# A change to a kernel

A Trainium2 kernel in raw Bass. Each change is traced through the code before it is run; then its result is given, and at the end why.

## The inputs

From the reference program:

~~~python
D_MODEL = 1024
BATCH = 1
SEQ = 256
DEPTH = 1
D_MIX = D_MODEL
RWKV_WIDTH = D_MIX // 2
RWKV_HEAD_DIM = 64
RWKV_HEADS = RWKV_WIDTH // RWKV_HEAD_DIM
DECAY_LORA = 64
ICLR_LORA = 64
GATE_LORA = 128
GLA_V_WIDTH = D_MIX - RWKV_WIDTH
GLA_HEADS = 4
GLA_DV = GLA_V_WIDTH // GLA_HEADS
GLA_DK = GLA_DV // 2
GLA_K_WIDTH = GLA_HEADS * GLA_DK
GLA_GATE_LORA = 16
GLA_TAU = 16.0
GLA_CHUNK = 16
N_GROUPS = 4
EXPERTS_PER_GROUP = 8
N_EXPERTS = N_GROUPS * EXPERTS_PER_GROUP
TOP_K = 2
D_EXPERT = 512
MOE_BLOCK = 128
RMS_EPS = 1e-6
RWKV_GN_EPS = 64e-5
RWKV_SPLITS = (RWKV_WIDTH, RWKV_WIDTH, RWKV_WIDTH, DECAY_LORA, DECAY_LORA, ICLR_LORA, ICLR_LORA, GATE_LORA)
GLA_SPLITS = (GLA_K_WIDTH, GLA_K_WIDTH, GLA_V_WIDTH, GLA_GATE_LORA, GLA_GATE_LORA, GLA_V_WIDTH)
RWKV_COLS = sum(RWKV_SPLITS)
D_IN_PROJ = RWKV_COLS + sum(GLA_SPLITS)
DEPTH_2 = 2
N_EVEN = (DEPTH_2 + 1) // 2
N_ODD = DEPTH_2 // 2
Q_BLOCK = 128
EPS = 1e-6
SB_HEADS = 8
SB_HEAD_DIM = 64
MLA_HEADS = 8
def setup_inputs(seed=0):
    out = dict(first_inputs(seed))
    for name, value in second_inputs(seed + 1).items():
        if name != "x":
            out[name + "_2"] = value
    return out
def setup_inputs(seed=0):
    import zlib
    import numpy as np
    out = dict(_drawn_inputs(seed))
    spreads = {}
    factors = {'rw_ln_b': 4.122,
     'moe_b_coarse': 3.5,
     'moe_b_fine': 3.016,
     'att_q_latent_norm_2': 5.425,
     'att_kv_latent_norm_2': 3.754,
     'att_q_norm_2': 3.385,
     'att_k_norm_2': 4.162,
     'ssm_norm_2': 42.958,
     'ssm_a_re_2': 200.0,
     'dffn_norm_2': 5.68,
     'moe_norm_2': 4.348,
     'ssm_a_im_2': 2.9,
     'ssm_log_dt_2': 2.913,
     'ssm_b_re_2': 2.863,
     'ssm_b_im_2': 3.255,
     'ssm_c_re_2': 2.995,
     'ssm_c_im_2': 2.827}
    for name, (base, spread) in spreads.items():
        noise = np.random.default_rng([zlib.crc32(name.encode()), seed]).standard_normal(out[name].shape)
        drawn = base * np.exp(spread * noise) if base else spread * noise
        out[name] = jnp.asarray(drawn.astype(out[name].dtype))
    for name, factor in factors.items():
        out[name] = (out[name] * factor).astype(out[name].dtype)
    return out
~~~

## The kernel

This version passes the check below. Parts that the changes do not touch are left out, as marked.

~~~python
from contextlib import ExitStack
import numpy as np
import concourse.bass as bass
from concourse import mybir
F32 = mybir.dt.float32
ALU = mybir.AluOpType
ACT = mybir.ActivationFunctionType
AXX = mybir.AxisListType.X
P = 128
T = 256
TT = T // P
D = 1024
KT = D // P
CH = 64
NCH = T // CH
HD = 64
NH = 8
HP = NH // 2
NLEV = 6
DIRS = 2
W = NH * HD
EXPM = float(np.exp(np.float32(-0.5)))
EPS = 1e-6
GN_EPS = 64e-5
RW_COLS = 1920
GL_Q = RW_COLS
GL_V = GL_Q + 512
GL_GATE = GL_V + 512
GL_OG = GL_GATE + 32
AT_V = 1024
AT_CQ = 1536
AT_KR = AT_CQ + 256 + 128
MR, MN, MQK = 32, 64, 96
N_E1, F1 = 32, 512
N_E2, F2 = 8, 3584
FC = 512
NFC = F2 // FC
CAP = P
HALF = CAP // 2
PAR = {}
# ... lines 41 to 46 left out
NPAR = _n
ROW = {}
# ... lines 49 to 53 left out
NROW = _n
def constants():
# ... lines 56 to 71 left out
    k["reset"] = np.concatenate([np.tile(t % CH != 0, (P, 1)), np.tile(t % CH != CH - 1, (P, 1))], 1)
    k["iota"] = np.tile(np.arange(CAP), (P, 1))
# ... lines 74 to 84 left out
CONST_COLS = {n: a.shape[1] for n, a in constants().items()}
# ... lines 86 to 90 left out
NCONST = _n
class Ring:
    def __init__(self, banks, filled, emptied, stages):
        self.banks, self.filled, self.emptied = banks, filled, emptied
        self.at, n = {}, 0
        for name, count in stages:
            self.at[name] = n
            n += count
        self.total = n
    def bank(self, n):
        return self.banks[n % 4]
    def claim(self, pe, n):
        if n >= 4:
            pe.wait_ge(self.emptied, n - 3)
        return self.banks[n % 4]
    def take(self, eng, n):
        eng.wait_ge(self.filled, n + 1)
        return self.banks[n % 4]
    def landed(self, eng, n):
        eng.wait_ge(self.emptied, n + 1)
class Own:
    def __init__(self, eng, sem):
        self.eng, self.sem, self.n = eng, sem, 0
    def __call__(self, ins):
        ins.then_inc(self.sem, 1)
        self.n += 1
        return self.n
    def settle(self):
        if self.n:
            self.eng.wait_ge(self.sem, self.n)
def block_kernel(nc, a, out):
    ctx = ExitStack()
    with ctx:
        def sb(name, shape, dt=F32, stack=None):
            return (stack or ctx).enter_context(nc.sbuf_tensor(name, shape, dt))
        def sem(name):
            return ctx.enter_context(nc.semaphore(name))
# ... lines 128 to 135 left out
        def pcol(name, i=0, n=1):
            o = PAR[name][0] + i
            return par[:, o:o + n]
        def row(name):
            o, n = ROW[name]
            return rows[:, o:o + n]
        def cst(name, i=0, n=None):
            o, m = C0[name]
            n = m if n is None else n
            return con[:, o + i * n:o + i * n + n]
        ident = cst("ident")
        psum = [ctx.enter_context(nc.psum_tensor(f"ps{i}", [P, 512], F32)) for i in range(8)]
# ... lines 148 to 183 left out
        AR = sb("AR", [P, 4, TT, 2, P], stack=rw)
        BK = sb("BK", [P, 2, 4, T], stack=rw)
        BKh = sb("BKh", [P, 2, 4, T], stack=rw)
        BKt = sb("BKt", [P, 2, W], stack=rw)
        AM = sb("AM", [P, NH, P], stack=rw)
        LN = sb("LN", [P, NH, 2, P], stack=rw)
        MQ = sb("MQ", [P, NH, 2, P], stack=rw)
        L1 = sb("L1", [P, NH, P], stack=rw)
        X = sca[:, 0, :].rearrange("p (h c) -> p h c", h=NH)
        XT = sca[:, 1, :].rearrange("p (h c) -> p h c", h=NH)
        WM = sca[:, 2, :].rearrange("p (h c) -> p h c", h=NH)
        TAM = L1
        Rf = sb("Rf", [P, TT, 4, P], stack=rw)
        GT = sb("GT", [P, NCH, 4, HD], stack=rw)
        Hc = sb("Hc", [P, NCH, 4, HD], stack=rw)
        S = sb("S", [P, NCH, 4, HD], stack=rw)
# ... lines 200 to 249 left out
        over = sb("over", [P, 1], mybir.dt.int32, stack=ffn)
        sel = sb("sel", [P, 2, TT, CAP], stack=ffn)
        selT = sb("selT", [CAP, T], stack=ffn)
        xgT = sb("xgT", [P, 2, KT, CAP], stack=ffn)
        sgx = sb("sgx", [CAP, FC], stack=ffn)
        hsb = sb("hsb", [CAP, FC], stack=ffn)
        hTs = sb("hTs", [P, 4, CAP], stack=ffn)
        yacc = sb("yacc", [CAP, D], stack=ffn)
        ffn.close()
# ... lines 259 to 298 left out
        route_known = sem("route_known")
        gu_read = sem("gu_read")
        down_read = sem("down_read")
        s5_arg = sem("s5_arg")
        s5_val = sem("s5_val")
        s5_mat = sem("s5_mat")
        s5_h = sem("s5_h")
        y_sum = sem("y_sum")
        y_gelu = sem("y_gelu")
        glu_sig = sem("glu_sig")
        out_ready = sem("out_ready")
        out_done = sem("out_done")
        inv_items = 4 + 4 + 2 + (NLEV - 1) * 2 + (NLEV - 2) * 2 + (NLEV - 1) * 2 + 4
        V = Ring(psum[0:4], v_filled, v_emptied, [
            ("ln1", 4), ("gl_z", 2)]
            + [(f"gl{d}_{n}", c) for d in range(DIRS) for n, c in (("q", 2), ("h", 2), ("y", 2))]
            + [("rw_p", 8), ("kk", 2)]
            + [(f"rw{d}_{n}", c) for d in range(DIRS) for n, c in (("t0", inv_items), ("t1", inv_items), ("s", 2), ("y", 2))]
            + [("bonus", 1), ("gate", 2), ("mixT", 4), ("wout", 4), ("ln2", 4), ("route1", 1), ("rank1", 1),
               ("att", 4), ("lat", 2), ("q_up", 4), ("kv_up", 4), ("heads", 3 * NH), ("wout2", 4),
               ("dffn", 4), ("ffn", 4 * NFC), ("ssm", 4), ("u", 2), ("s5", 24), ("glu", 4),
               ("moe", 4), ("route2", 1), ("rank2", 1)])
        S_ = Ring(psum[4:8], s_filled, s_emptied, [
            ("gl_qk", 2), ("gl_v", 2), ("gl_g", 1), ("gl_og", 2), ("gl0_kt", 1), ("gl1_kt", 1),
            ("vt", 2)]
            + [(f"rw{d}_{n}", c) for d in range(DIRS) for n, c in (("lora", 4), ("t0", 8), ("t1", 8))]
            + [("lat", 2), ("sqk", 4), ("sv", 2), ("headsT", 8)]
            + [("pair", 4 * HP)]
            + [("ffn", 4 * NFC), ("glu", 4)])
        class Experts:
            def __init__(self, name, count, nfc, used, last_s, twos=None):
                self.name, self.count, self.nfc, self.used, self.last_s = name, count, nfc, used, last_s
                self.twos = twos
                self.pair = name == "twos"
                self.hid_filled, self.hid_emptied = sem(name + "_hid_filled"), sem(name + "_hid_emptied")
                self.out_filled, self.out_emptied = sem(name + "_out_filled"), sem(name + "_out_emptied")
                self.dense_silu = sem(name + "_dense_silu")
                self.x_filled, self.x_emptied = sem(name + "_x_filled"), sem(name + "_x_emptied")
                self.y_filled, self.y_emptied = sem(name + "_y_filled"), sem(name + "_y_emptied")
                self.z_filled, self.z_emptied = sem(name + "_z_filled"), sem(name + "_z_emptied")
                self.silu, self.sel_ready = sem(name + "_silu"), sem(name + "_sel_ready")
                self.sel_weighted = sem(name + "_sel_weighted")
                full = self.items(False, False)
                self.len = len(full)
                self.first_len = self.len - 1
                self.back = {n: i - self.len for i, n in enumerate(full)}
            def items(self, first, last):
                out = []
                for c in range(self.nfc):
                    out += [f"gate{c}"] + [f"hT{c}"] * (not (first and c == 0)) + [f"up{c}"]
                    if c == self.nfc - 1 and not last:
                        out += ["ga", "gb"]
                    if c == min(1, self.nfc - 1):
                        out += ["selT"]
                return out
            def walk(self, eng, expert):
                expert(0, 0, 2, True, False)
                base = 2 + self.first_len
                with eng.Fori(0, self.count // 2 - 1) as i:
                    expert(i, 1, base + 2 * self.len * i, False, False)
                    expert(i, 2, base + 2 * self.len * i + self.len, False, False)
                i = self.count // 2 - 1
                expert(i, 1, base + 2 * self.len * i, False, True)
                return base + 2 * self.len * i + self.len - 2
            def phase(self, k, first):
                return 2 if first else (2 + self.first_len + (self.len if k == 2 else 0)) % 4
        loads, uses = {}, [0] * 6
        def use(name, i):
            uses[i] += 1
            loads[name] = (i, uses[i])
        for n, i in (("g0", 0), ("g1", 1), ("g2", 2), ("g3", 0), ("r0", 1), ("r1", 2), ("r2", 0), ("r3", 1),
                     ("o0", 2), ("o1", 0)):
            use(n, i)
        moe1_use = list(uses)
        uses = [u + N_E1 // 2 for u in uses]
        for n, i in (("a3", 0), ("a0", 1), ("a1", 2), ("a2", 3), ("p0", 4), ("p1", 5)):
            use(n, i)
        ffn_use = list(uses)
        for u in range(NFC):
            for j in range(3):
                use(f"f{u}_{j}", 3 * (u % 2) + j)
        for n, i in (("s0", 3), ("s1", 4), ("s2", 5)):
            use(n, i)
        moe2_use = list(uses)
        moe1_twos = Experts("twos", N_E1 // 2, 1, moe1_use, S_.at["rw1_t1"] + 7)
        moe1 = Experts("moe1", N_E1, 1, moe1_use, S_.at["rw1_t1"] + 7, moe1_twos)
        moe2 = Experts("moe2", N_E2, NFC, moe2_use, S_.at["glu"] + 3)
# ... lines 386 to 398 left out
        def scores_item(kind, h):
            return V.at["heads"] + 3 * h + ("stick", "latent", "sums").index(kind)
        def pair_item(kind, hp):
            return S_.at["pair"] + 4 * hp + ("turned0", "turned1", "stick", "latent").index(kind)
        def s5_item(kind, i):
            return V.at["s5"] + (2 * i + max(i - 1, 0) if kind == "in" else (23 if i == 7 else 3 * i + 4))
        def arrived(eng, name):
            i, n = loads[name]
            eng.wait_ge(slot_in[i], 16 * n)
            return slot[i]
        win = a["w_in"][0].rearrange("(t p) n -> p t n", p=P)
        ROOTS = ["ln1", "gla", "kk", "gn", "ln2", "lnf", "att", "lat", "heads", "dffn", "ssm", "moe"]
        NORMS = ["ln1", "ln2", "att", "dffn", "ssm", "moe"]
        block = ctx.enter_context(nc.Block())
        @block.sync
        def _(sp):
            def load(name, src, ring=None, item=None):
                if isinstance(ring, Ring):
                    sp.wait_ge(ring.filled, item + 1)
                elif ring is not None:
                    sp.wait_ge(ring, item)
                i, n = loads[name]
                sp.dma_start(slot[i][:, 0:src.shape[1], 0:src.shape[2]], src).then_inc(slot_in[i], 16)
# ... lines 422 to 441 left out
            def unit(parity, gate, up, down, vwait, swait):
                s = 3 * parity
                if vwait is not None:
                    sp.wait_ge(gu_read, vwait)
                sp.dma_start(slot[s][:], gate.rearrange("(t p) n -> p t n", p=P)).then_inc(slot_in[s], 16)
                sp.dma_start(slot[s + 1][:], up.rearrange("(t p) n -> p t n", p=P)).then_inc(slot_in[s + 1], 16)
                if swait is not None:
                    sp.wait_ge(down_read, swait)
                sp.dma_start(slot[s + 2][:].rearrange("p a b -> p (a b)").rearrange("p (t n) -> p t n", t=4),
                             down.rearrange("(t p) n -> p t n", p=P)).then_inc(slot_in[s + 2], 16)
# ... lines 452 to 455 left out
            def pair_of_units(experts_, free):
                for part in range(3):
                    if free is not None and part != 1:
                        sp.wait_ge(down_read if part else gu_read, free)
                    for m, e in enumerate(experts_):
                        w = (g1, u1, d1)[part][bass.ds(e, 1), :, :].rearrange("o k n -> (o k) n") \
                            if free is not None else (g1, u1, d1)[part][e]
                        o = slot[3 * m + part]
                        if part == 2:
# ... lines 465 to 471 left out
            aw = a["att_w_in_2"][0].rearrange("(t p) n -> p t n", p=P)
            load("a3", aw[:, :, 1536:1952], gu_read, N_E1)
            load("a0", aw[:, :, 0:512])
            load("a1", aw[:, :, 512:1024], down_read, N_E1)
# ... lines 476 to 483 left out
            for u in range(NFC):
# ... lines 485 to 495 left out
                unit(u % 2, fg[:, c], fu[:, c], fd[c, :], vw, sw)
            load("s0", a["ssm_w_in_2"][0].rearrange("(t p) n -> p t n", p=P), gu_read, N_E1 + NFC - 1)
            glu = a["ssm_w_glu_2"][0].rearrange("(t p) n -> p t n", p=P)
            for n, k in (("s1", 0), ("s2", 1)):
# ... lines 500 to 521 left out
        def _(pe):
            def mm(o, l, r, start=True, stop=True):
                return nc.tensor.matmul(o, l, r, start=start, stop=stop)
            def turn(n):
                for j in range(4):
                    b = V.claim(pe, n + j)
                    for k in range(2):
                        for t in range(TT):
                            c = (2 * j + k) * P
                            last = nc.tensor.transpose(b[:, k * T + t * P:k * T + t * P + P],
                                                       xn[:, t, c:c + P], ident)
                    last.then_inc(V.filled, 1)
            def project_T(o, w, c, width=P):
                for k in range(KT):
                    last = mm(o, w[:, k, c:c + width], hT[:, k, :], k == 0, k == KT - 1)
                return last
            def project(o, w, t, c, n):
                for k in range(KT):
                    last = mm(o, hT[:, k, t * P:t * P + P], w[:, k, c:c + n], k == 0, k == KT - 1)
                return last
# ... lines 542 to 777 left out
            pe.wait_ge(mixed, 2)
            turn(V.at["mixT"])
            V.landed(pe, V.at["mixT"] + 3)
            def out_proj(names, n):
                for c, name in enumerate(names):
                    w = arrived(pe, name)
                    for t in range(TT):
                        project(V.claim(pe, n + 2 * c + t)[:, :], w, t, 0, 512).then_inc(V.filled, 1)
            out_proj(("o0", "o1"), V.at["wout"])
            def expert(parity, loaded, hid, out_, vn, sn):
                vf, ve, vp = hid
                sf, se, sp_ = out_
                gate, up, down = slot[3 * parity:3 * parity + 3]
                down = down[:].rearrange("p a b -> p (a b)").rearrange("p (t n) -> p t n", t=4)
                pe.wait_ge(slot_in[3 * parity], 16 * loaded[0])
                pe.wait_ge(slot_in[3 * parity + 1], 16 * loaded[1])
                for f in range(4):
                    pe.wait_ge(ve, vn + f - 3)
                    b = V.bank(vp + f)
                    project_T(b[:, 0:T], gate, f * P)
                    project_T(b[:, T:2 * T], up, f * P).then_inc(vf, 1)
                pe.wait_ge(slot_in[3 * parity + 2], 16 * loaded[2])
                pe.wait_ge(ve, vn + 4)
                for t in range(TT):
                    for c in range(2):
                        pe.wait_ge(se, sn + 2 * t + c - 3)
                        b = S_.bank(sp_ + 2 * t + c)
                        for f in range(4):
                            last = mm(b[:, :], hact[:, parity, f, t * P:t * P + P],
                                      down[:, f, c * 512:c * 512 + 512], f == 0, f == 3)
                        last.then_inc(sf, 1)
            def dense(x):
                with pe.Fori(0, x.count * x.nfc // 2) as i:
                    for s in range(2):
                        k = [x.used[3 * s + j] + i + 1 for j in range(3)]
                        expert(s, k, (x.hid_filled, x.hid_emptied, 0), (x.out_filled, x.out_emptied, 0),
                               8 * i + 4 * s + 4, 8 * i + 4 * s + 4)
            def gathered(x):
                columns = [(m, slice(m * HALF, m * HALF + HALF)) for m in range(2)] if x.pair else [(0, slice(0, CAP))]
                def hidden(bank, b, half, parity, arrived_):
                    js = (half, 3 + half) if x.pair else (3 * parity + half,)
                    for j, count in zip(js, arrived_):
                        pe.wait_ge(slot_in[j], 16 * count)
                    for q in range(KT):
                        for m, c_ in columns:
                            last = mm(psum[bank % 4][c_, :], xgT[:, b, q, c_], slot[js[m]][:, q, :], q == 0, q == KT - 1)
                    last.then_inc(x.x_filled, 1)
                def gather(n, b, bank):
                    for j in range(2):
                        if n is not None:
                            pe.wait_ge(x.x_emptied, n + j - 3)
                        o = psum[(bank + j) % 4]
                        for k in range(4):
                            c = (4 * j + k) * P
                            for t in range(TT):
                                last = mm(o[:, k * CAP:k * CAP + CAP], xn[:, t, c:c + P], sel[:, b, t, :],
                                          t == 0, t == 1)
                        last.then_inc(x.x_filled, 1)
                def turn_hidden(n, bank, up_item):
                    pe.wait_ge(x.x_emptied, up_item + 1)
                    o = psum[bank % 4]
                    for f in range(4):
                        last = nc.tensor.transpose(o[:, f * CAP:f * CAP + CAP], hsb[:, f * P:f * P + P], ident)
                    last.then_inc(x.x_filled, 1)
                def down_proj(n, c, parity, arrived_, before):
                    js = (2, 5) if x.pair else (3 * parity + 2,)
                    w = [slot[j][:].rearrange("p a b -> p (a b)").rearrange("p (t n) -> p t n", t=4) for j in js]
                    for j, count in zip(js, arrived_):
                        pe.wait_ge(slot_in[j], 16 * count)
                    pe.wait_ge(x.x_emptied, n + 1)
                    if c == 0 and before is not None:
                        pe.wait_ge(x.y_emptied, 2 * before + 2)
                    for h in range(2):
                        for f in range(4):
                            for m, c_ in columns:
                                last = mm(psum[4 + h][c_, :], hTs[:, f, c_], w[m][:, f, h * 512:h * 512 + 512],
                                          c == 0 and f == 0, c == x.nfc - 1 and f == 3)
                        if c == x.nfc - 1:
                            last.then_inc(x.y_filled, 1)
                def scatter(e):
                    pe.wait_ge(x.y_emptied, 2 * e + 4)
                    for j in range(4):
                        pe.wait_ge(x.z_emptied, 4 * e + j + 1)
                        t, c = j // 2, j % 2
                        mm(psum[6 + j % 2][:, :], selT[:, t * P:t * P + P],
                           yacc[:, c * 512:c * 512 + 512]).then_inc(x.z_filled, 1)
                def loaded(i, k, c, j):
                    if x.pair:
                        return [x.used[3 * m + j] + 2 * i + k + 1 for m in range(2)]
                    u = k * x.nfc + c
                    return [x.used[3 * (u % 2) + j] + x.nfc * i + u // 2 + 1]
                def one(i, k, base, first, last):
                    at = {n: j for j, n in enumerate(x.items(first, last))}
                    ph = x.phase(k, first)
                    b = k % 2
                    e = 2 * i + k
                    for c in range(x.nfc):
                        par = (k * x.nfc + c) % 2
                        n = base + at[f"gate{c}"]
                        if c == 0:
                            pe.wait_ge(x.x_emptied, 2 if first else base + x.back["gb"] + 1)
                        if not (first and c == 0):
                            pe.wait_ge(x.x_emptied, n - 3)
                        hidden(ph + at[f"gate{c}"], b, 0, par, loaded(i, k, c, 0))
                        if f"hT{c}" in at:
                            n = base + at[f"hT{c}"]
                            pe.wait_ge(x.x_emptied, n - 3)
                            turn_hidden(n, ph + at[f"hT{c}"],
                                        base + (at[f"up{c - 1}"] if c else x.back[f"up{x.nfc - 1}"]))
                        n = base + at[f"up{c}"]
                        if not (first and c == 0):
                            pe.wait_ge(x.x_emptied, n - 3)
                        hidden(ph + at[f"up{c}"], b, 1, par, loaded(i, k, c, 1))
                        if f"hT{c}" in at:
                            ki, cc = (k, c - 1) if c else (k - 1, x.nfc - 1)
                            down_proj(base + at[f"hT{c}"], cc, 1 - par,
                                      loaded(i, ki, cc, 2), (e if c else e - 1) if not first else None)
                        if c == x.nfc - 1 and not last:
                            pe.wait_ge(x.sel_ready, e + 2)
                            gather(base + at["ga"], 1 - b, ph + at["ga"])
                        if c == min(1, x.nfc - 1):
                            if not first:
                                scatter(e - 1)
                            pe.wait_ge(x.x_emptied, base + at["selT"] - 3)
                            if x.pair:
                                pe.wait_ge(x.sel_weighted, e + 1)
                            o = psum[(ph + at["selT"]) % 4]
                            for t in range(TT):
                                r = nc.tensor.transpose(o[:, t * P:t * P + P], sel[:, b, t, :], ident)
                            r.then_inc(x.x_filled, 1)
                pe.wait_ge(x.sel_ready, 1)
                gather(None, 0, 0)
                n = x.walk(pe, one)
                pe.wait_ge(x.x_emptied, n - 3)
                up_item = n - len(x.items(False, True)) + x.items(False, True).index(f"up{x.nfc - 1}")
                turn_hidden(n, x.phase(1, False) + len(x.items(False, True)), up_item)
                i = x.count // 2 - 1
                down_proj(n, x.nfc - 1, (x.nfc + x.nfc - 1) % 2, loaded(i, 1, x.nfc - 1, 2), x.count - 1)
                scatter(x.count - 1)
            def experts(x, rank_item):
                pe.wait_ge(ranked, 1 if x is moe1 else 2)
                b = V.claim(pe, rank_item)
                n = x.count
                mm(b[:, 0:n], cst("before"), msk[:, 0, 0:n])
                mm(b[:, n:2 * n], cst("before"), msk[:, 1, 0:n], True, False)
                mm(b[:, n:2 * n], cst("ones"), msk[:, 0, 0:n], False, True)
                mm(b[:, 2 * n:3 * n], cst("ones"), msk[:, 0, 0:n], True, False)
                mm(b[:, 2 * n:3 * n], cst("ones"), msk[:, 1, 0:n], False, True).then_inc(V.filled, 1)
                V.landed(pe, rank_item)
                S_.landed(pe, x.last_s)
                either(pe, x, dense, gathered)
            pe.wait_ge(normed, 2)
            turn(V.at["ln2"])
            V.landed(pe, V.at["ln2"] + 3)
            pe.wait_ge(router_in, 16)
            b = V.claim(pe, V.at["route1"])
            for t in range(TT):
                last = project(b[:, t * 36:t * 36 + 36], wr, t, 0, 36)
            last.then_inc(V.filled, 1)
            experts(moe1, V.at["rank1"])
            pe.wait_ge(normed, 3)
            turn(V.at["att"])
            V.landed(pe, V.at["att"] + 3)
            w = arrived(pe, "a3")
            for t in range(TT):
                project(S_.claim(pe, S_.at["lat"] + t)[:, 0:416], w, t, 0, 416).then_inc(S_.filled, 1)
            for i in range(2):
                w = arrived(pe, f"a{i}")
                for j in range(2):
                    b = S_.claim(pe, S_.at["sqk"] + 2 * i + j)
                    for k in range(2):
                        last = project_T(b[:, k * T:k * T + T], w, (2 * j + k) * P)
                    last.then_inc(S_.filled, 1)
            pe.wait_ge(lat_ready, 1)
            for j in range(2):
                b = V.claim(pe, V.at["lat"] + j)
                for k in range(2 - j):
                    for t in range(TT):
                        c = (2 * j + k) * P
                        last = nc.tensor.transpose(b[:, k * T + t * P:k * T + t * P + P], lat[:, t, c:c + P], ident)
                last.then_inc(V.filled, 1)
            V.landed(pe, V.at["lat"] + 1)
# ... lines 960 to 974 left out
            pe.wait_ge(heads_ready, 1)
            for i, src in enumerate((qh, kh)):
                for j in range(4):
                    b = S_.claim(pe, S_.at["headsT"] + 4 * i + j)
                    for k in range(2):
                        for t in range(TT):
                            last = nc.tensor.transpose(b[0:MQK, k * T + t * P:k * T + t * P + P],
                                                       src[:, t, 2 * j + k, :], ident)
                    last.then_inc(S_.filled, 1)
            def scores(h):
                o, hp = 64 * (h % 2), h // 2
                b = V.claim(pe, scores_item("stick", h))
                mm(b[:, 0:T], sqkT[o:o + 64, 4 + hp, 0:P], sqkT[o:o + 64, hp, :])
                mm(b[:, T:T + P], sqkT[o:o + 64, 4 + hp, P:T], sqkT[o:o + 64, hp, P:T]).then_inc(V.filled, 1)
                b = V.claim(pe, scores_item("latent", h))
                mm(b[:, 0:P], qhT[:, h, 0:P], khT[:, h, 0:P])
                mm(b[:, P:3 * P], qhT[:, h, P:T], khT[:, h, :]).then_inc(V.filled, 1)
            S_.landed(pe, S_.at["headsT"] + 7)
            scores(0)
            for h in range(NH):
# ... lines 995 to 997 left out
                mm(b[:, 0:P], cst("after"), lf[:, 0:P])
                mm(b[:, P:T], cst("after"), lf[:, P:T], True, False)
                mm(b[:, P:T], cst("ones"), lf[:, T:T + P], False, True)
                mm(b[:, T:T + P], cst("after"), lf[:, T:T + P]).then_inc(V.filled, 1)
                if h + 1 < NH:
# ... lines 1003 to 1005 left out
                for k in range(3):
                    last = nc.tensor.transpose(b[:, k * P:k * P + P], mp[:, k * P:k * P + P], ident)
                last.then_inc(S_.filled, 1)
                if h % 2 == 0:
                    pair = S_.claim(pe, pair_item("stick", hp))
                pe.wait_ge(w_ready, h + 1)
                mm(pair[o:o + 64, 0:T], sV[:, 0, h * 64:h * 64 + 64], wT[:, 0:T], True, False)
                last = mm(pair[o:o + 64, P:T], sV[:, 1, h * 64:h * 64 + 64], wT[:, T:T + P], False, True)
                if h % 2 == 0:
                    last.then_inc(w_read, 1)
# ... lines 1016 to 1019 left out
                for k in range(2):
                    o = 64 * k
                    src = pTt[:, k, :]
                    mm(b[o:o + 64, 0:T], mV[:, 0, h - 1 + k, :], src[:, 0:T], True, False)
                    last = mm(b[o:o + 64, P:T], mV[:, 1, h - 1 + k, :], src[:, T:T + P], False, True)
                last.then_inc(S_.filled, 1)
            S_.landed(pe, pair_item("latent", HP - 1))
            out_proj(("p0", "p1"), V.at["wout2"])
            pe.wait_ge(normed, 4)
            turn(V.at["dffn"])
            V.landed(pe, V.at["dffn"] + 3)
            for u in range(NFC):
# ... lines 1032 to 1034 left out
            pe.wait_ge(normed, 5)
            turn(V.at["ssm"])
            V.landed(pe, V.at["ssm"] + 3)
            w = arrived(pe, "s0")
# ... lines 1039 to 1045 left out
            def s5_in(i):
                for m in range(2):
                    j = 2 * i + m
                    o = 32 * (j % 4)
                    b = V.claim(pe, s5_item("in", i) + m)
                    for k in range(2):
                        last = mm(b[:, k * T:k * T + T], bT[o:o + 32, j // 4, k, :], uT[o:o + 32, j // 4, :])
                    last.then_inc(V.filled, 1)
# ... lines 1054 to 1056 left out
            for i in range(8):
                pe.wait_ge(s5_h, i + 1)
                b = V.claim(pe, s5_item("out", i))
                for m in range(2):
                    j = 2 * i + m
                    o = 32 * (j % 4)
                    mm(b[o:o + 32, 0:T], cT[:, j, 0, :], hst[:, m, 0, :], True, False)
                    last = mm(b[o:o + 32, 0:T], cT[:, j, 1, :], hst[:, m, 1, :], False, True)
                last.then_inc(V.filled, 1)
# ... lines 1066 to 1090 left out
        def _(act):
            own = Own(act, act_own)
            def f(o, i, func, bias=0.0, scale=1.0, **k):
                return nc.scalar.activation(o, i, func, bias=bias, scale=scale, **k)
            def root(name, o, i):
                act.wait_ge(meansq, ROOTS.index(name) + 1)
                f(o, i, ACT.Sqrt).then_inc(rooted, 1)
            def empty(n, *moves):
                b = S_.take(act, n)
                for o, pick, scale in moves:
                    last = f(o, pick(b), ACT.Copy, scale=scale)
                last.then_inc(S_.emptied, 1)
# ... lines 1103 to 1167 left out
            root("gn", st[:, 64:80], st[:, 48:64])
            def gates(phase, n, credit, filled, emptied, done):
                for h in range(4):
                    act.wait_ge(filled, n + h + 1)
                    act.wait_ge(emptied, n + h - 1 + credit)
                    b = V.bank(phase + h)
                    f(sg[:, h % 2, :], b[:, 0:T], ACT.Silu).then_inc(done, 1)
            def dense(x):
                with act.Fori(0, x.count * x.nfc) as i:
                    gates(0, 4 * i, 4, x.hid_filled, x.hid_emptied, x.dense_silu)
            def gathered(x):
                def one(i, k, base, first, last):
                    at = {n: j for j, n in enumerate(x.items(first, last))}
                    ph = x.phase(k, first)
                    for c in range(x.nfc):
                        act.wait_ge(x.x_filled, base + at[f"gate{c}"] + 1)
                        if not (first and c == 0):
                            up = at[f"up{c - 1}"] if c else x.back[f"up{x.nfc - 1}"]
                            act.wait_ge(x.x_emptied, base + up + 1)
                        f(sgx[:, :], psum[(ph + at[f"gate{c}"]) % 4][:, :], ACT.Silu).then_inc(x.silu, 1)
                x.walk(act, one)
            root("ln2", st[:, 4:6], st[:, 2:4])
# ... lines 1190 to 1210 left out
            def soft(h):
                act.wait_ge(z_ready, h + 1)
                own(f(za[:, 1, :], za[:, 0, :], ACT.Abs))
                own.settle()
                own(f(za[:, 1, :], za[:, 1, :], ACT.Exp, scale=-1.0))
                own.settle()
                f(za[:, 1, :], za[:, 1, :], ACT.Ln, bias=1.0).then_inc(z_soft, 1)
            def probabilities(h):
                act.wait_ge(maxed, h + 1)
                for q, c in enumerate((slice(0, P), slice(P, 3 * P))):
                    last = f(mp[:, c], mz[:, c], ACT.Exp, bias=st[:, 24 + q:25 + q], scale=MQK ** -0.5,
                             accum_out=st[:, 26 + q:27 + q])
                last.then_inc(p_exp, 1)
# ... lines 1224 to 1264 left out
        def _(dve):
            own = Own(dve, dve_own)
            vec = nc.vector
            def tt(o, x, y, op):
                return vec.tensor_tensor(o, x, y, op)
            def ts(o, x, s1, op0, s2=None, op1=None):
                return vec.tensor_scalar(o, x, s1, s2, op0, op1) if op1 is not None else \
                    vec.tensor_scalar(o, x, s1, None, op0)
            def stt_(o, x, s, y, op0, op1):
                return vec.scalar_tensor_tensor(out=o, in0=x, scalar=s, in1=y, op0=op0, op1=op1)
            def do(ins):
                own(ins)
                own.settle()
            def signal(ins, s, value):
                ins.then_inc(s, 1)
                dve.wait_ge(s, value)
            def flat(x):
                return x.rearrange("p a b -> p (a b)")
            def spread(col, n):
                return col.unsqueeze(2).to_broadcast([col.shape[0], col.shape[1], n])
            def tiled(x, n):
                return x.unsqueeze(1).to_broadcast([x.shape[0], n, x.shape[1]])
            def rooted_(name):
                dve.wait_ge(rooted, ROOTS.index(name) + 1)
            def mean_square(name, i, o, n, eps):
                signal(ts(o, i, 1.0 / n, ALU.mult, eps, ALU.add), meansq, ROOTS.index(name) + 1)
# ... lines 1291 to 1306 left out
            def turned(n, gain=None):
                for j in range(4):
                    b = V.take(dve, n + j)
                    for k in range(2):
                        c = 2 * j + k
                        if gain:
                            last = ts(hT[:, c, :], b[:, k * T:k * T + T], pcol(gain, c), ALU.mult)
                        else:
                            last = vec.tensor_copy(hT[:, c, :], b[:, k * T:k * T + T])
                    last.then_inc(V.emptied, 1)
            def add_out(n):
                for c in range(2):
                    for t in range(TT):
                        b = V.take(dve, n + 2 * c + t)
                        o = x_sb[:, t, c * 512:c * 512 + 512]
                        tt(o, b[:, :], o, ALU.add).then_inc(V.emptied, 1)
                V.landed(dve, n + 3)
# ... lines 1324 to 1574 left out
            def top_two(k, n, t, group):
                do(ts(wexp[:, t, 0:n], wexp[:, t, 0:n], st[:, 20 + t:21 + t], ALU.mult))
                do(stt_(wexp[:, t, 0:n], lm[:, t, 0:n], top[:, t, 1:2], wexp[:, t, 0:n], ALU.is_ge, ALU.mult))
# ... lines 1578 to 1594 left out
            for t in range(TT):
                top_two(0, 32, t, True)
            def unit(hid, out_, n, sn, credit, silus, parity, weight):
                vf, ve, vp, done = hid
                sf, se, sp_ = out_
                for f in range(4):
                    dve.wait_ge(vf, n + f + 1)
                    dve.wait_ge(done, silus + f + 1)
                    b = V.bank(vp + f)
                    tt(hact[:, parity, f, :], b[:, T:2 * T], sg[:, f % 2, :], ALU.mult).then_inc(ve, 1)
                dve.sem_inc(gu_read, 1)
                dve.wait_ge(se, sn + credit)
                for t in range(TT):
                    for c in range(2):
                        dve.wait_ge(sf, sn + 2 * t + c + 1)
                        b = S_.bank(sp_ + 2 * t + c)
                        o = x_sb[:, t, c * 512:c * 512 + 512]
                        stt_(o, b[:, :], weight(t), o, ALU.mult, ALU.add).then_inc(se, 1)
                dve.sem_inc(down_read, 1)
            def dense(x):
                dve.sem_inc(x.hid_emptied, 4)
                dve.sem_inc(x.out_emptied, 4)
                with dve.Fori(0, x.count * x.nfc // 2) as i:
                    for s in range(2):
                        u = 2 * i + s
                        e = u // x.nfc if x.nfc > 1 else u
                        unit((x.hid_filled, x.hid_emptied, 0, x.dense_silu), (x.out_filled, x.out_emptied, 0),
                             4 * u, 4 * u, 4, 4 * u, s, lambda t: wexp[:, t, bass.ds(e, 1)])
                dve.wait_ge(x.out_emptied, 4 + 4 * x.count * x.nfc)
            def gathered(x):
                gain = "moe" if x is moe2 else "ln2"
                each = 2 if x.pair else 1
                def choose(e, b):
                    for t in range(TT):
                        for m in range(each):
                            n_ = CAP // each
                            ins = ts(sel[:, b, t, m * n_:m * n_ + n_], cst("iota")[:, 0:n_],
                                     rank[:, t, bass.ds(each * e + m, 1)], ALU.is_equal)
                    ins.then_inc(x.sel_ready, 1)
                def weigh(e, b):
                    dve.wait_ge(x.sel_ready, e + 1)
                    for t in range(TT):
                        for m in range(2):
                            o = sel[:, b, t, m * HALF:m * HALF + HALF]
                            ins = ts(o, o, wexp[:, t, bass.ds(2 * e + m, 1)], ALU.mult)
                    ins.then_inc(x.sel_weighted, 1)
                def take(n):
                    dve.wait_ge(x.x_filled, n + 1)
                def places(n, bank, b):
                    for j in range(2):
                        take(n + j)
                        for k in range(4):
                            c = 4 * j + k
                            ins = ts(xgT[:, b, c, :], psum[(bank + j) % 4][:, k * CAP:k * CAP + CAP], pcol(gain, c),
                                     ALU.mult)
                        ins.then_inc(x.x_emptied, 1)
                def outputs(e):
                    for h in range(2):
                        dve.wait_ge(x.y_filled, 2 * e + h + 1)
                        vec.tensor_copy(yacc[:, h * 512:h * 512 + 512], psum[4 + h][:, :]).then_inc(x.y_emptied, 1)
                    dve.sem_inc(down_read, 2 if x.pair else min(2, x.nfc))
                def add(e):
                    dve.wait_ge(x.z_emptied, 4 * e + 2)
                    for j in range(4):
                        t, c = j // 2, j % 2
                        dve.wait_ge(x.z_filled, 4 * e + j + 1)
                        o = x_sb[:, t, c * 512:c * 512 + 512]
                        if x.pair:
                            ins = tt(o, psum[6 + j % 2][:, :], o, ALU.add)
                        else:
                            ins = stt_(o, psum[6 + j % 2][:, :], wexp[:, t, bass.ds(e, 1)], o, ALU.mult, ALU.add)
                        ins.then_inc(x.z_emptied, 1)
                def one(i, k, base, first, last):
                    at = {n: j for j, n in enumerate(x.items(first, last))}
                    ph = x.phase(k, first)
                    b = k % 2
                    e = 2 * i + k
                    if x.pair:
                        weigh(e, b)
                    if not last:
                        choose(e + 1, 1 - b)
                    for c in range(x.nfc):
                        dve.wait_ge(x.silu, x.nfc * e + c + 1)
                        dve.sem_inc(x.x_emptied, 1)
                        if f"hT{c}" in at:
                            take(base + at[f"hT{c}"])
                            vec.tensor_copy(hTs[:, :, :].rearrange("p a b -> p (a b)"),
                                            psum[(ph + at[f"hT{c}"]) % 4][:, :]).then_inc(x.x_emptied, 1)
                            if c >= 2:
                                dve.sem_inc(down_read, 1)
                        take(base + at[f"up{c}"])
                        tt(hsb[:, :], psum[(ph + at[f"up{c}"]) % 4][:, :], sgx[:, :], ALU.mult).then_inc(x.x_emptied, 1)
                        dve.sem_inc(gu_read, each)
                        if c == 0 and not first:
                            outputs(e - 1)
                        if c == x.nfc - 1 and not last:
                            places(base + at["ga"], ph + at["ga"], 1 - b)
                        if c == min(1, x.nfc - 1):
                            if not first:
                                add(e - 1)
                            take(base + at["selT"])
                            vec.tensor_copy(selT[:, :], psum[(ph + at["selT"]) % 4][:, 0:T]).then_inc(x.x_emptied, 1)
                dve.sem_inc(x.y_emptied, 2)
                dve.sem_inc(x.z_emptied, 2)
                choose(0, 0)
                places(0, 0, 0)
                n = x.walk(dve, one)
                take(n)
                vec.tensor_copy(hTs[:, :, :].rearrange("p a b -> p (a b)"),
                                psum[(x.phase(1, False) + len(x.items(False, True))) % 4][:, :]).then_inc(x.x_emptied, 1)
                outputs(x.count - 1)
                add(x.count - 1)
                dve.wait_ge(x.z_emptied, 4 * x.count + 2)
            def ranks(k, x, item):
                n = x.count
                own.settle()
                for t in range(TT):
                    do(ts(msk[:, t, 0:n], lm[:, t, 0:n], top[:, t, 1:2], ALU.is_ge))
                signal(vec.memset(st[:, 92:93], 0.0), ranked, k)
                b = V.take(dve, item)
                own(vec.tensor_reduce(cnt[:, 0:1], b[:, 2 * n:3 * n], AXX, ALU.max))
                stt_(rank[:, :, 0:n], b[:, 0:2 * n].rearrange("p (t e) -> p t e", t=TT), 1.0, msk[:, :, 0:n],
                     ALU.add, ALU.mult).then_inc(V.emptied, 1)
                V.landed(dve, item)
                own.settle()
                do(ts(rank[:, :, 0:n], rank[:, :, 0:n], -1.0, ALU.add))
                do(ts(cnt[:, 1:2], cnt[:, 0:1], HALF + 0.5, ALU.is_ge))
                signal(stt_(over[:, :], cnt[:, 0:1], CAP + 0.5, cnt[:, 1:2], ALU.is_ge, ALU.add), route_known, k)
            ranks(1, moe1, V.at["rank1"])
            either(dve, moe1, dense, gathered)
            norm("lnf", x_sb)
            signal(tt(x_sb[:, :, :], x_sb[:, :, :], tiled(row("lnf"), TT), ALU.mult), mixed, 3)
            norm("att")
            turned(V.at["att"], "att")
            S_.landed(dve, S_.at["lat"] + 1)
            for t in range(TT):
                for i, (lo, n) in enumerate(((0, 256), (256, 128))):
                    own(vec.tensor_tensor_reduce(out=sqr[:, lo:lo + n], in0=lat[:, t, lo:lo + n],
                                                 in1=lat[:, t, lo:lo + n], scale=1.0 / n, scalar=0.0, op0=ALU.mult,
                                                 op1=ALU.add, accum_out=st[:, 8 + 2 * t + i:9 + 2 * t + i]))
                own.settle()
            mean_square("lat", st[:, 8:12], st[:, 16:20], 1, EPS)
            rooted_("lat")
            do(vec.reciprocal(st[:, 20:24], st[:, 20:24]))
            for t in range(TT):
                for i, (lo, n) in enumerate(((0, 256), (256, 128))):
                    x = lat[:, t, lo:lo + n]
                    do(ts(x, x, st[:, 20 + 2 * t + i:21 + 2 * t + i], ALU.mult))
# ... lines 1743 to 1765 left out
            sqh = sqr[:, :].rearrange("p (h c) -> p h c", h=NH)
            for i, x in enumerate((qh, kh)):
                for t in range(TT):
                    do(tt(sqh, x[:, t], x[:, t], ALU.mult))
# ... lines 1770 to 1775 left out
            rpv = [rp[:, i, :].rearrange("p (h c) -> p h c", h=NH) for i in range(3)]
            for i, x in enumerate((qh, kh)):
                for t in range(TT):
                    do(tt(x[:, t], x[:, t], spread(stt[:, 2 * i + t, :], MQK), ALU.mult))
# ... lines 1780 to 1791 left out
            def edge(x):
                return x.rearrange("p (a b) -> p a b", a=3)[:, 0::2, :]
            def stick_scores(h):
                b = V.take(dve, scores_item("stick", h))
                vec.tensor_copy(za[:, 0, :], b[:, 0:3 * P]).then_inc(V.emptied, 1)
                V.landed(dve, scores_item("stick", h))
                signal(vec.memset(st[:, 91:92], 0.0), z_ready, h + 1)
            def latent_max(h):
                b = V.take(dve, scores_item("latent", h))
                own(tt(edge(mz), edge(b[:, 0:3 * P]), tiled(cst("causal"), 2), ALU.add))
                own.settle()
                vec.tensor_copy(mz[:, P:2 * P], b[:, P:2 * P]).then_inc(V.emptied, 1)
                V.landed(dve, scores_item("latent", h))
                own(vec.tensor_reduce(st[:, 22:23], mz[:, 0:P], AXX, ALU.max))
                do(vec.tensor_reduce(st[:, 23:24], mz[:, P:3 * P], AXX, ALU.max))
                if h:
                    dve.wait_ge(S_.filled, pair_item(f"turned{(h - 1) % 2}", (h - 1) // 2) + 1)
                signal(ts(st[:, 24:26], st[:, 22:24], -(MQK ** -0.5), ALU.mult), maxed, h + 1)
# ... lines 1810 to 1815 left out
                signal(tt(edge(lf), edge(lf), tiled(cst("before"), 2), ALU.mult), fails, h + 1)
# ... lines 1817 to 1834 left out
                signal(tt(edge(wT), edge(wT), tiled(cst("before"), 2), ALU.mult), w_ready, h + 1)
# ... lines 1836 to 1888 left out
            def s5_table(n, j0, jn):
                c, s = spread(q(14)[:, j0:j0 + jn], n), spread(q(15)[:, j0:j0 + jn], n)
                re, mi = rot[:, 0, j0:j0 + jn, 0:n], rot[:, 1, j0:j0 + jn, 0:n]
                ra, rb = rot[:, 0, j0:j0 + jn, n:2 * n], rot[:, 1, j0:j0 + jn, n:2 * n]
                ta, tb = rtm[:, 0, :, 0:n], rtm[:, 1, :, 0:n]
                own(tt(ta, mi, s, ALU.mult))
                own(tt(tb, mi, c, ALU.mult))
                own(tt(ra, re, c, ALU.mult))
                own(tt(rb, re, s, ALU.mult))
                own.settle()
                own(tt(ra, ra, ta, ALU.subtract))
                do(tt(rb, rb, tb, ALU.add))
# ... lines 1901 to 1992 left out
_RAW = ["x", "w_in", "rw_g2", "w_out", "moe_w_gate", "moe_w_up", "moe_w_down", "att_w_in_2", "att_w_q_up_2",
# ... lines 1994 to 2026 left out
def kernel(**inputs):
# ... lines 2028 to 2033 left out
    for name, v in given.items():
        arrays[f"in_{name}"] = v = np.ascontiguousarray(v)
        aps[name] = nc.dram_tensor(f"in_{name}", v.shape, mybir.dt.from_np(v.dtype), kind="ExternalInput").ap()
    out = nc.dram_tensor("out", (1, T, D), F32, kind="ExternalOutput").ap()
# ... lines 2038 to 2041 left out
~~~

## The check

Each version is built for the chip and then run in the instruction-level simulator with its race detector on. The run must end, and the outputs must be finite and agree with the reference within bounds. A version can fail by a data race, a semaphore race, a deadlock, NaN or inf, wrong values, a read of memory that it has not written, or a refusal by the build. The simulator fills memory that was never written with NaN and refuses most reads of bytes that still belong to an earlier tile. The race detector takes semaphore waits and drains, with what follows from them, as order. Queue order serves between TensorE's matmuls and transposes, except in the row-tile case below; on another engine it does not order a compute instruction's write after an earlier compute instruction's read, whatever the distance. It also counts as data races, when nothing orders them, two engines on one PSUM bank and 32-partition quadrant, reads included; two matmuls from different row tiles of one tiling mode into one bank and quadrant; and two Pool instructions in which different Q7 cores both read or both write the same 16 partitions, the cores being counted from each operand's start partition. A wait on an engine's compute instruction covers its earlier compute instructions. Most reads of SBUF or PSUM bytes last written under another tensor's name are refused, padding included.

## Change 1, to the kernel above

~~~diff
--- before.py
+++ after.py
@@ -340,9 +340,11 @@
                 self.sel_weighted = sem(name + "_sel_weighted")
                 full = self.items(False, False)
                 self.len = len(full)
-                self.first_len = self.len - 1
+                self.first_len = len(self.items(True, False))
                 self.back = {n: i - self.len for i, n in enumerate(full)}
             def items(self, first, last):
+                if self.pair:
+                    return ["gate0", "up0"] + ["ga", "gb"] * (not last) + ["hT0", "selT"]
                 out = []
                 for c in range(self.nfc):
                     out += [f"gate{c}"] + [f"hT{c}"] * (not (first and c == 0)) + [f"up{c}"]
@@ -899,14 +901,40 @@
                             if not first:
                                 scatter(e - 1)
                             pe.wait_ge(x.x_emptied, base + at["selT"] - 3)
-                            if x.pair:
-                                pe.wait_ge(x.sel_weighted, e + 1)
                             o = psum[(ph + at["selT"]) % 4]
                             for t in range(TT):
                                 r = nc.tensor.transpose(o[:, t * P:t * P + P], sel[:, b, t, :], ident)
                             r.then_inc(x.x_filled, 1)
+                def one_pair(i, k, base, first, last):
+                    at = {n: j for j, n in enumerate(x.items(first, last))}
+                    ph, b, e = x.phase(k, first), k % 2, 2 * i + k
+                    pe.wait_ge(x.x_emptied, 2 if first else base + x.back["gb"] + 1)
+                    if not first:
+                        pe.wait_ge(x.x_emptied, base + at["gate0"] - 3)
+                    hidden(ph + at["gate0"], b, 0, 0, loaded(i, k, 0, 0))
+                    if not first:
+                        scatter(e - 1)
+                        pe.wait_ge(x.x_emptied, base + at["up0"] - 3)
+                    hidden(ph + at["up0"], b, 1, 0, loaded(i, k, 0, 1))
+                    if not last:
+                        pe.wait_ge(x.sel_ready, e + 2)
+                        gather(base + at["ga"], 1 - b, ph + at["ga"])
+                    n = base + at["hT0"]
+                    pe.wait_ge(x.x_emptied, n - 3)
+                    turn_hidden(n, ph + at["hT0"], base + at["up0"])
+                    down_proj(n, 0, 0, loaded(i, k, 0, 2), None if first else e)
+                    pe.wait_ge(x.x_emptied, base + at["selT"] - 3)
+                    pe.wait_ge(x.sel_weighted, e + 1)
+                    o = psum[(ph + at["selT"]) % 4]
+                    for t in range(TT):
+                        r = nc.tensor.transpose(o[:, t * P:t * P + P], sel[:, b, t, :], ident)
+                    r.then_inc(x.x_filled, 1)
                 pe.wait_ge(x.sel_ready, 1)
                 gather(None, 0, 0)
+                if x.pair:
+                    x.walk(pe, one_pair)
+                    scatter(x.count - 1)
+                    return
                 n = x.walk(pe, one)
                 pe.wait_ge(x.x_emptied, n - 3)
                 up_item = n - len(x.items(False, True)) + x.items(False, True).index(f"up{x.nfc - 1}")
@@ -1669,8 +1697,6 @@
                     ph = x.phase(k, first)
                     b = k % 2
                     e = 2 * i + k
-                    if x.pair:
-                        weigh(e, b)
                     if not last:
                         choose(e + 1, 1 - b)
                     for c in range(x.nfc):
@@ -1694,10 +1720,38 @@
                                 add(e - 1)
                             take(base + at["selT"])
                             vec.tensor_copy(selT[:, :], psum[(ph + at["selT"]) % 4][:, 0:T]).then_inc(x.x_emptied, 1)
+                def turn(n, bank):
+                    take(n)
+                    vec.tensor_copy(hTs[:, :, :].rearrange("p a b -> p (a b)"),
+                                    psum[bank % 4][:, :]).then_inc(x.x_emptied, 1)
+                def one_pair(i, k, base, first, last):
+                    at = {n: j for j, n in enumerate(x.items(first, last))}
+                    ph, b, e = x.phase(k, first), k % 2, 2 * i + k
+                    weigh(e, b)
+                    if not last:
+                        choose(e + 1, 1 - b)
+                    dve.wait_ge(x.silu, e + 1)
+                    dve.sem_inc(x.x_emptied, 1)
+                    if not first:
+                        add(e - 1)
+                    take(base + at["up0"])
+                    tt(hsb[:, :], psum[(ph + at["up0"]) % 4][:, :], sgx[:, :], ALU.mult).then_inc(x.x_emptied, 1)
+                    dve.sem_inc(gu_read, 2)
+                    if not last:
+                        places(base + at["ga"], ph + at["ga"], 1 - b)
+                    turn(base + at["hT0"], ph + at["hT0"])
+                    outputs(e)
+                    take(base + at["selT"])
+                    vec.tensor_copy(selT[:, :], psum[(ph + at["selT"]) % 4][:, 0:T]).then_inc(x.x_emptied, 1)
                 dve.sem_inc(x.y_emptied, 2)
                 dve.sem_inc(x.z_emptied, 2)
                 choose(0, 0)
                 places(0, 0, 0)
+                if x.pair:
+                    x.walk(dve, one_pair)
+                    add(x.count - 1)
+                    dve.wait_ge(x.z_emptied, 4 * x.count + 2)
+                    return
                 n = x.walk(dve, one)
                 take(n)
                 vec.tensor_copy(hTs[:, :, :].rearrange("p a b -> p (a b)"),
~~~

### Trace

1. The diff, hunk by hunk.
 - `Experts`: `first_len` becomes `len(self.items(True, False))`; for the pair, `items` returns gate0, up0, (ga, gb), hT0, selT. Touches `back`, `phase`, `walk`, and so every x_filled/x_emptied count.
 - PE: `one` loses its sel_weighted wait. New `one_pair` does gate, scatter(e-1), up, gather, turn, down, selT transpose. Touches banks 0-7, `xgT`, `hsb`, `hTs`, `selT`, `yacc`, `sel`.
 - PE tail: the pair walks `one_pair`, then `scatter(x.count - 1)`, and returns.
 - DVE `one`: loses `weigh`.
 - DVE: new `turn` and `one_pair`; same buffers, plus gu_read and down_read.
 - DVE tail: walk, `add(x.count - 1)`, final z_emptied wait, return.

2. Item numbering. Full pair list: gate0 0, up0 1, ga 2, gb 3, hT0 4, selT 5, so `len` = 6 and `first_len` = 6. `back`: up0 -5, gb -3, hT0 -2, selT -1. The twos have count 16. In `walk`, the first base is 2, then 8 and 14 for i=0, 20 and 26 for i=1, and 92 for the last, whose list is gate0, up0, hT0, selT. `phase` gives 2 for the first, (2+6)%4 = 0 for k=1 and (2+6+6)%4 = 2 for k=2. Bases 8, 14, 20, 92 modulo 4 are 0, 2, 0, 0, which agrees. `self.pair` is assigned before `items` is called. For moe1 and moe2 the first list lacks only hT0, so `first_len` stays len-1.

3. Do fills and empties follow that order? PE fills gate, up, ga, gb, hT0, selT. DVE empties by `sem_inc` after silu, the `hsb` multiply, two `places`, `turn`, and the `selT` copy. Same order. ACT's unchanged `one` waits x_emptied at base-5+1 = base-4, the previous up0 (item 3, count 4 at base 8), so `sgx` is free before it is overwritten. Closed.

4. Can it hang? First trip, base 2: gate needs 2 (`places(0,0,0)`), up needs nothing, gather needs x_emptied 1 and 2 (n-3 = 4-3), hT0 needs 3 and up0 emptied at 4, `down_proj` needs 7, selT needs 4 and sel_weighted 1. DVE issues `weigh(0,0)` before its silu wait, so that arrives. Second trip, base 8: gate waits 6, up 6, ga 7, gb 8, hT0 needs 9 and 10, `down_proj` 13, y_emptied 2*1+2 = 4, which is 2 plus the two copies of `outputs(0)`. DVE's `add(0)` waits z_filled 1 to 4, supplied by scatter(0), which PE issues before up0; no cycle. Last trip, base 92: hT0 is item 94, with waits 91, 94 and 95. Closed.

5. Weights: `loaded` for the pair gives used+2i+k+1 for parts 0, 1 and 2 alike, and the down projection now belongs to the same e. DVE still adds 2 to gu_read and 2 to down_read per pair. The tail of the loader is partly left out; the visible `pair_of_units` waits fit. Down part e must be in before `outputs(e)`, and its slot is freed by `outputs(e-1)`.

6. Overwrites of shared buffers. `hTs` in `turn` for e follows `outputs(e-1)`, which waited y_filled of the last down matmuls. `hsb` for e follows the hT0 take of e-1. `weigh(e, b)` alters `sel` after `places` of e-1 took both gathers; `choose(e+1, 1-b)` follows the selT take of e-1. `yacc` in `outputs(e)` follows `add(e-1)`, which waited the fourth z_filled. The `selT` copy of e also follows `add(e-1)`, so overwriting `selT` is safe against scatter(e-1). Those close.

7. The opposite direction: is scatter(e-1)'s read of `selT` ordered after DVE's write? The writer is `vec.tensor_copy(selT[:, :], ...)` with `.then_inc(x.x_emptied, 1)`, item base-1, so its completion is x_emptied = base. The reader is `mm(psum[6 + j % 2][:, :], selT[:, t * P:t * P + P], ...)`.
 Take e=1, base 8. Item 7 is selT of pair 0; its copy makes x_emptied 8. Before scatter(0), PE waits `base + x.back["gb"] + 1` = 8-3+1 = 6, which is gb of pair 0, then `base + at["gate0"] - 3` = 5. Then come the slot_in waits and the gate matmuls. None reaches 8.

8. Do scatter's own waits cover it? `pe.wait_ge(x.y_emptied, 2 * e + 4)` with e=0 is 4, met by `outputs(0)`. But DVE's order is `outputs(e)`, then `take(base + at["selT"])`, then the copy, so y_emptied 4 precedes the copy. `z_emptied` for j=0 and j=1 is 1 and 2, both met by the opening `dve.sem_inc(x.z_emptied, 2)`. Only j=2 (3) and j=3 (4) need `add(0)`, which DVE issues after the copy. So j=0 and j=1, both t=0, read `selT[:, 0:128]` with nothing ordering them after the copy.

9. Could another wait imply it? The slot_in waits for pair 1's gates chain from DMA gated by gu_read, which DVE increments before `places`, earlier than the copy. PE's own transposes into the selT bank only feed the copy. sel_ready was waited earlier, and sel_weighted for e=1 comes after. In the former `one`, scatter came after `down_proj`, whose `pe.wait_ge(x.x_emptied, n + 1)` with n = base+1 lay beyond the selT item; in the new order that wait is behind scatter. Finding: PE read and DVE write of `selT` are unordered.

10. Does it recur? Middle, base 20 (e=3): waits are 18 and 17, while the copy is 20; z_emptied for scatter(2), j=0 is 9 and `add(1)` leaves 10. Last: after the walk, scatter(15) waits y_emptied 34, met by `outputs(15)`, and z_emptied 61 and 62, met after `add(14)`; the copy, item 95, count 96, is not waited for at all. Here no gate matmuls separate them, so at scatter(15) PE goes from its transposes and the y_emptied wait directly to reading `selT`. The transposes need only sel_weighted and x_emptied 94, so the copy may still be waiting; stale `selT` of pair 14 is possible. The Trainium skill's architecture page states that engines run in parallel and meet only through semaphores, so queue order helps nothing here.

11. Is this path run? `over` is 0 only when the largest count is at most 64, with a mean of 16 per expert from 256 tokens and two choices over 32; the body of `either` is left out, but the twos branch is the expected one for such counts.

12. Forecast: if the pair path runs, the missing order on `selT` is met on every schedule by a detector that follows waits, first at scatter(0) in pair 1. Wrong values from stale `selT` are a later possibility, at the tail. Counts, banks and the other buffers close. The version should be stopped by a data race on SBUF `selT` between DVE's copy and PE's scatter matmul.

Verdict before the run: it fails with a data race (chance of passing: 5 in 100).

### Result

The version failed with a data race.

~~~text
RaceCondition: Single-core race (core 0)
READ(selT) without proper synchronization with prior op WRITE(selT) which is DVE instruction #499, but this READ is only synchronized with DVE instructions through #498.
Prior Instruction I-8210 : DVE TensorCopy wait:S[twos_x_filled]>=8 out=[dt.float32@selT_set:[[256, 128], [1, 256]]] in=[dt.float32@ps3_set:[[512, 128], [1, 256]]]  update:S[twos_x_emptied]++1
Current Instruction I-2877 :  PE Matmult wait:S[twos_z_emptied]>=R[PE_tmp_2874] out=[dt.float32@ps6_set:[[512, 128], [1, 512]]] in=[dt.float32@yacc_set:[[1024, 128], [1, 512]], dt.float32@selT_set:[[256, 128], [1, 128]]] start_tensor_calc=True stop_tensor_calc=True tile_size=(128, 128) tile_position=(0, 0)  update:S[twos_z_filled]++1
~~~

## Trying a fix

Steps 7 to 10 found this fault. WRITE(selT) is DVE #499, whose update brings `twos_x_emptied` to 8; READ(selT) is PE's scatter matmul, ordered only through #498. Scatter needs every increment through that copy. The tail scatter has the same gap and needs its own wait.

~~~diff
--- before.py
+++ after.py
@@ -914,4 +914,5 @@
                     hidden(ph + at["gate0"], b, 0, 0, loaded(i, k, 0, 0))
                     if not first:
+                        pe.wait_ge(x.x_emptied, base + at["gate0"] + 1)
                         scatter(e - 1)
                         pe.wait_ge(x.x_emptied, base + at["up0"] - 3)
@@ -933,5 +934,6 @@
                 gather(None, 0, 0)
                 if x.pair:
-                    x.walk(pe, one_pair)
+                    n = x.walk(pe, one_pair)
+                    pe.wait_ge(x.x_emptied, n)
                     scatter(x.count - 1)
                     return
~~~

Waiting for `base + 1` counts both the copy and the gate's `sem_inc`; waiting for `base` there could let that increment stand in for the copy. The next increment, up0's, follows the wait. DVE reaches the gate increment before `add(e - 1)`, so no cycle forms. At the tail `walk` returns 92 + 6 - 2 = 96, the last copy's count. The remaining risk is another hidden race, or the loader's left-out lines; passing is likely. Chance of passing: 82 in 100.

The patched version passed the check.

The run confirms both waits together; neither hunk ran alone, and the patched version was not run on a chip. The patch cures the fault: `base + 1` and 96 both count the copy's own increment. It gives up the overlap of `scatter(e - 1)` with ACT's Silu, since the gate's `sem_inc` follows that; the gate matmuls may still overlap the copy, and scatter stays ahead of up0. The forecast's loader risk concerned left-out lines.

## Why change 1 failed

A read on PE is ordered after DVE's write by a wait that reaches the write's own increment or that of a later DVE compute instruction, directly or through other waits; one on the instruction before it does not do so. That is why scatter's j=2 and j=3, which wait for `add(e)` of the same pair, were ordered and j=0 and j=1 were not. The message shows this, and the Trainium skill's architecture page agrees: engines meet only through semaphores. Before the change scatter stood behind `down_proj`, whose `pe.wait_ge(x.x_emptied, n + 1)` was base+2. A chip could be harmed too: PE may read the previous pair's `selT`, most likely at the tail (not run).

The trace in hindsight. Steps 7 and 8 decided it: 6 and 5 against the needed 8, y_emptied 4 coming before the copy, z_emptied already met.

Step 10 is false in "The transposes need only sel_weighted and x_emptied 94": their own wait is `base + at["selT"] - 3` = 92+3-3 = 92, and `down_proj` has already waited 95. The tail finding stands, as 95 is still short of 96.

Step 11's guess that the pair path runs rested on the left-out `either`; the twos semaphores in the message settle it. Steps 5 and 9 leaned on the partly left-out loader. The tail race of step 10 is closed in the patched version, which waits 96.

To carry over. When a consumer is moved earlier in an engine's stream, recount which of its remaining waits reaches the producer's own increment or that of a later compute instruction on the producer's engine, in the loop and again after the last trip; a wait on the producer engine's preceding instruction does not cover the write.
